# A change to a kernel

A Trainium2 kernel in Tile. Each change is traced through the code before it is run; then its result is given, and at the end why.

## The inputs

From the reference program:

~~~python
D_MODEL = 1024
BATCH = 1
SEQ = 256
DEPTH = 2
GRID_W = 64
CTX_LEN = 256
HEAD_DIM = 64
D_MIX = D_MODEL
CONV_CH = D_MIX // 4
NA_HEADS = (3 * D_MIX // 8) // HEAD_DIM
NA_DIM = NA_HEADS * HEAD_DIM
SW_HEADS = (D_MIX - CONV_CH - NA_DIM) // HEAD_DIM
SW_KV_HEADS = 2
SW_DIM = SW_HEADS * HEAD_DIM
SW_KV_DIM = SW_KV_HEADS * HEAD_DIM
CONV_WIDTH = 3
NA_WIN_R = 8
NA_WIN_C = 16
NA_QB = 16
NA_KB = NA_QB + NA_WIN_C
SW_RADIUS = 128
SW_BLOCK = 128
ROPE_THETA = 10000.0
D_FF = 2816
N_EXPERTS = 8
TOP_K = 2
D_FF_EXPERT = 3584
N_DENSE = (DEPTH + 1) // 2
N_MOE = DEPTH // 2
EPS = 1e-6
NEG_INF = -1e30
Q_SPLITS = [CONV_CH, 2 * CONV_CH, 3 * CONV_CH, 3 * CONV_CH + NA_DIM]
KV_OFF = 3 * CONV_CH + NA_DIM + SW_DIM
KV_SPLITS = [NA_DIM, 2 * NA_DIM, 2 * NA_DIM + SW_KV_DIM]
KV_WIDTH = 2 * NA_DIM + 2 * SW_KV_DIM
D_IN = KV_OFF + KV_WIDTH
kernel_name = "hybrid_ctxprefix_conv_natten_swa_moe"
_drawn_inputs = setup_inputs
def setup_inputs(seed: int = 0) -> dict:
    key = jax.random.key(seed)
    ks = iter(jax.random.split(key, 24))
    def nrm(shape, scale):
        return jax.random.normal(next(ks), shape, jnp.float32) * scale
    return {
        'x': nrm((BATCH, SEQ, D_MODEL), 1.0),
        'c': nrm((BATCH, D_MODEL), 1.0),
        'ctx': nrm((BATCH, CTX_LEN, D_MODEL), 1.0),
        'c_ctx': nrm((D_MODEL,), 1.0),
        'w_ada': nrm((DEPTH, D_MODEL, 6 * D_MODEL), 0.5 * D_MODEL ** -0.5),
        'b_ada': nrm((DEPTH, 6 * D_MODEL), 0.02),
        'g_norm1': 1.0 + nrm((DEPTH, D_MODEL), 0.02),
        'g_norm2': 1.0 + nrm((DEPTH, D_MODEL), 0.02),
        'w_in': nrm((DEPTH, D_MODEL, D_IN), D_MODEL ** -0.5),
        'conv_w': nrm((DEPTH, CONV_WIDTH, CONV_CH), CONV_WIDTH ** -0.5),
        'na_rpb': nrm((DEPTH, NA_HEADS, 2 * NA_WIN_R - 1, 2 * NA_WIN_C - 1), 0.1),
        'sw_sink': nrm((DEPTH, SW_HEADS), 0.5),
        'g_mix': 1.0 + nrm((DEPTH, D_MIX), 0.02),
        'w_out': nrm((DEPTH, D_MIX, D_MODEL), D_MIX ** -0.5),
        'ffn_w_gate': nrm((N_DENSE, D_MODEL, D_FF), D_MODEL ** -0.5),
        'ffn_w_up': nrm((N_DENSE, D_MODEL, D_FF), D_MODEL ** -0.5),
        'ffn_w_down': nrm((N_DENSE, D_FF, D_MODEL), D_FF ** -0.5),
        'w_router': nrm((N_MOE, D_MODEL, N_EXPERTS), D_MODEL ** -0.5),
        'moe_w_gate': nrm((N_MOE, N_EXPERTS, D_MODEL, D_FF_EXPERT), D_MODEL ** -0.5),
        'moe_w_up': nrm((N_MOE, N_EXPERTS, D_MODEL, D_FF_EXPERT), D_MODEL ** -0.5),
        'moe_w_down': nrm((N_MOE, N_EXPERTS, D_FF_EXPERT, D_MODEL), D_FF_EXPERT ** -0.5),
        'g_final': 1.0 + nrm((D_MODEL,), 0.02),
    }
def setup_inputs(seed=0):
    import zlib
    import numpy as np
    out = dict(_drawn_inputs(seed))
    spreads = {}
    factors = {'g_norm1': 3.727,
     'g_norm2': 3.225,
     'na_rpb': 8.0,
     'sw_sink': 8.0,
     'g_mix': 4.162,
     'g_final': 2.737}
    for name, (base, spread) in spreads.items():
        noise = np.random.default_rng([zlib.crc32(name.encode()), seed]).standard_normal(out[name].shape)
        drawn = base * np.exp(spread * noise) if base else spread * noise
        out[name] = __import__('jax').numpy.asarray(drawn.astype(out[name].dtype))
    for name, factor in factors.items():
        out[name] = (out[name] * factor).astype(out[name].dtype)
    return out
~~~

## The kernel

This version passes the check below. Parts that the changes do not touch are left out, as marked.

~~~python
from contextlib import ExitStack
import numpy as np
import concourse.bass as bass
import concourse.tile as tile
from concourse import mybir
from concourse._compat import with_exitstack
F32 = mybir.dt.float32
F32R = mybir.dt.float32r
I32 = mybir.dt.int32
AF = mybir.ActivationFunctionType
OP = mybir.AluOpType
AX = mybir.AxisListType
PSUM = bass.MemoryType.PSUM
D = 1024
KC = D // 128
SEQ = 256
NTOK = 512
# ... lines 18 to 21 left out
NE = 8
# ... lines 23 to 25 left out
SLOTS = 128
# ... lines 27 to 29 left out
WCOLS = 2048
AHEAD = 2
DMA_NS = 2900
LAG_NS = 0
_C_LAYOUT = [("ident", 128), ("sel", 8), ("tri", 128), ("iota", 128), ("tie", 64),
             ("order", 24), ("perm", 128), ("cos", 256), ("sin", 256), ("nam", 64), ("band", 512)]
# ... lines 36 to 42 stand in the diff
    i = np.arange(128)
    c["ident"] = np.eye(128)
    c["tri"] = (i[:, None] < i[None, :]).astype(np.float32)
    perm = np.zeros((128, 128))
    for m in range(128):
        if (m // 16) % 2 == 0:
# ... lines 49 to 67 left out
    c["order"] = np.broadcast_to(np.concatenate([RANK_AT, 32.0 * np.array(GROUPS), e]), (128, 24))
# ... lines 69 to 72 left out
    return np.ascontiguousarray(np.concatenate([np.asarray(c[n], np.float32) for n, _ in _C_LAYOUT], axis=1))
# ... lines 74 to 77 left out
class _Fill:
# ... lines 79 to 81 left out
        self.after = []
# ... lines 83 to 85 left out
    def step(self):
        while self.gens:
            try:
                t = next(self.gens[0])
                for x in self.after:
                    x[0] -= 1
                self.run_after(0)
                return t
            except StopIteration:
                self.gens.pop(0)
        if self.after:
            self.after.pop(0)[1]()
            return 1
        return None
# ... lines 100 to 102 left out
    def pull(self, ns):
# ... lines 104 to 107 left out
        while self.credit > 0:
            t = self.step()
# ... lines 110 to 112 left out
    def need(self, flag):
        while flag not in self.flags:
            assert self.step() is not None, flag
    def drain(self):
        while self.step() is not None:
            pass
class _Tensor:
    def __init__(self, eng):
        self.eng, self.ns = eng, 0.0
    def matmul(self, out, lhsT, rhs, **kw):
        self.ns += max(64, out.free_size()) * (4 if rhs.dtype == F32 else 1) / 2.4 / (4 if lhsT.shape[-1] == 32 else 1)
        return self.eng.matmul(out, lhsT, rhs, **kw)
    def transpose(self, out, in_, ident):
        self.ns += 107
        return self.eng.transpose(out, in_, ident)
class _Stream:
    def __init__(self, nc, units, ahead, now=None):
        self.nc, self.units, self.ahead = nc, units, ahead
        self.pools = []
        self.n_dma = self.n_conv = self.pos = 0
        self.raw, self.H, self.L, self.own = {}, {}, {}, {}
# ... lines 134 to 145 stand in the diff
            t = p[0].tile([128, WCOLS], F32, name=p[6], bufs=p[1])
            self.raw[self.n_dma] = t
            self.own[self.n_dma] = [p, None]
            self.free = max(self.free, self.now()) + DMA_NS
            self.here[self.n_dma] = self.free + LAG_NS
            for dst, src in u["dma"](t):
                self.nc.sync.dma_start(dst, src)
            self.n_dma += 1
    def conv(self, v):
        if v != self.n_conv or v >= self.n_dma:
            return False
        if self.units[v]["conv"]:
            p = min(self.pools, key=lambda p: p[5] - p[4])
# ... lines 159 to 162 left out
            self.H[v] = p[3].tile([128, WCOLS], F32R, name="wH", bufs=p[4])
            self.L[v] = p[3].tile([128, WCOLS], F32R, name="wL", bufs=p[4])
            n = self.units[v]["n"]
            w = self.units[v]["piece"]
            for i in range(0, n, w):
                self.pending.append((v, i, min(w, n - i), i + w >= n))
        self.n_conv += 1
        return True
    def tick(self):
        if not self.pending:
            self.look(self.pos - 1)
        if not self.pending:
            return
        v, i, w, last = self.pending.pop(0)
        s = slice(i, i + w)
        self.nc.scalar.activation(self.H[v][:, s], self.raw[v][:, s], AF.Copy)
        self.nc.vector.tensor_tensor(self.L[v][:, s], self.raw[v][:, s], self.H[v].bitcast(F32)[:, s],
                                     op=OP.subtract)
        if last:
            self.own[v][0][2] -= 1
            self.pump()
    def flush(self):
        while self.pending:
            self.tick()
    def get(self):
        u = self.pos
        self.pos += 1
        self.pump()
        while self.n_conv <= u:
            assert self.conv(self.n_conv)
        while any(p[0] <= u for p in self.pending):
            self.tick()
        self.look(u)
        return u
# ... lines 197 to 202 stand in the diff
    def done(self, u):
        if self.units[u]["conv"]:
            self.own[u][1][5] -= 1
        else:
            self.own[u][0][2] -= 1
        self.pump()
        self.look(u)
@with_exitstack
def tile_hybrid_moe(ctx: ExitStack, tc: tile.TileContext, I, out, dbg=None, stop=None):
# ... lines 212 to 214 left out
    def mpool(name, side=None, space=None, bufs=1):
        kw = {}
        if space is not None:
            kw["space"] = space
        if side is not None:
            kw["side"] = side
        return tc.tile_pool(name=name, bufs=bufs, **kw)
# ... lines 222 to 224 left out
    ringR = ctx.enter_context(mpool("ringR", LEFT))
# ... lines 226 to 235 left out
    def unit(f, conv=True, n=WCOLS, piece=512):
        return {"dma": f, "conv": conv, "n": n, "piece": piece}
    w_ada, w_in, w_out = I["w_ada"], I["w_in"], I["w_out"]
    def ada_unit(s, j, l=0):
        return unit(w2(w_ada[l], 6 * D, s * D + j * 256), conv=False)
    def kv_units(l):
        w = w_in[l]
        return [unit(cat(w2(w, D_IN, 1536, n=768, kc=2, k0=p * 256, width=896),
                         w2(w, D_IN, 2432, n=128, kc=2, k0=p * 256, dst0=768, width=896)), n=1792, piece=896)
                for p in range(4)]
# ... lines 246 to 260 left out
    for l, secs, at in ((0, (2, 3, 4), (0, 0, 0, 0, 0, 0, 0)), (1, (3, 4, 5), (0, 0, 0, 0, 0, 0, 0))):
# ... lines 262 to 267 left out
    def mix_units(l):
        return [w_in_unit(l, it[1]) if it[0] == "w" else ada_unit(it[2], it[3], it[1]) for it in MIX[l]]
    def wout_units(l):
        return [unit(w2(w_out[l], D, j * 256)) for j in range(4)]
    wg0, wu0, wd0 = I["ffn_w_gate"][0], I["ffn_w_up"][0], I["ffn_w_down"][0]
    FHALF = [(0, 12), (12, 10)]
    FFN = []
    ada1 = [("ada", 0, 5, j) for j in range(4)] + [("ada", 1, s_, j) for s_ in range(3) for j in range(4)]
    for hf, (f0, nf) in enumerate(FHALF):
        for j in range(nf // 2):
            FFN.append(("gu", hf, j))
            FFN += [ada1.pop(0) for _ in range(2 if hf == 0 else 1) if ada1]
        for oh in range(2):
            for a in range(0, nf, 4):
                FFN.append(("dn", hf, oh, a))
                FFN += [ada1.pop(0) for _ in range(1) if ada1]
    assert not ada1
    def ffn_units():
        us = []
        for it in FFN:
            if it[0] == "ada":
                us.append(ada_unit(it[2], it[3], it[1]))
            elif it[0] == "gu":
                f0 = FHALF[it[1]][0]
                us += [unit(w2(w, D_FF, (f0 + 2 * it[2]) * 128)) for w in (wg0, wu0)]
            else:
                _, hf, oh, a = it
                f0, nf = FHALF[hf]
                m = min(4, nf - a)
                us.append(unit(w2(wd0, D, oh * 512, n=512, kc=m, k0=(f0 + a) * 128, width=512), n=m * 512))
        return us
    mg, mu, md = I["moe_w_gate"][0], I["moe_w_up"][0], I["moe_w_down"][0]
    def w2_at(srcs, e, pitch, *a, **kw):
        size = srcs.shape[1] * srcs.shape[2]
        def f(t):
            return [(dst, bass.AP(tensor=srcs.tensor, offset=e * size + src.offset, ap=src.ap))
                    for dst, src in w2(srcs[0], pitch, *a, **kw)(t)]
        return f
    who = {0: 0}
    numi = []
    def expert(p):
        if p not in who:
            who[p] = nc.values_load(numi[0][0:1, p:p + 1], engines=[mybir.EngineType.SP], min_val=0, max_val=NE - 1)
        return who[p]
# ... lines 312 to 318 stand in the diff
                v = t.rearrange("p (k b c) -> p k b c", k=kc, b=2)
                out, e = [], expert(p)
                for b, srcs in enumerate((mg, mu)):
                    src = srcs[0][h * kc * 128:(h + 1) * kc * 128, f0:f0 + n].rearrange("(k p) c -> p k c", p=128)
# ... lines 323 to 329 stand in the diff
        prev = None
        for p in range(NE):
            for r, (f0, n) in enumerate(ROUNDS):
                if n < 1024:
                    us += [both(p, f0, n, h) for h in range(n * KC * 2 // WCOLS)]
                else:
                    kc = WCOLS // n
                    for w in (mg, mu):
                        us += [late(w, p, FE, f0, n=n, kc=kc, k0=h * kc * 128, width=n) for h in range(KC // kc)]
                if prev:
                    us += down(*prev)
                prev = (p, r)
        return us + down(*prev)
    def rest_units():
        us = []
        def down(e, b):
            if (e, b) == (NE - 1, NB - 1):
                return [unit(w2(md[e], D, h * 512, n=512, kc=4, k0=b * FB, width=512), piece=1024) for h in range(2)]
            return [unit(w2(md[e], D, 0, n=1024, kc=2, k0=b * FB + h * 256, width=1024), piece=1024)
                    for h in range(2)]
        prev = None
        for e in range(NE):
            for b in range(NB):
                for w in (mg, mu):
                    us += [unit(w2(w[e], FE, b * FB, n=512, kc=4, k0=h * 512, width=512), piece=1024)
                           for h in range(2)]
                if prev:
                    us += down(*prev)
                prev = (e, b)
        return us + down(*prev)
# ... lines 360 to 366 stand in the diff
    hx = ExitStack()
    xpool = hx.enter_context(mpool("xpool", RIGHT))
    xT = xpool.tile([128, KC, NTOK], F32, name="xT")
    hh = ExitStack()
    hpool = hh.enter_context(mpool("hpool", RIGHT))
    hH = hpool.tile([128, KC, NTOK], F32R, name="hH")
# ... lines 373 to 375 left out
    xin = bp.tile([128, 4, D], F32, name="xin")
# ... lines 377 to 382 left out
    C = {}
    o = 0
    cts = []
    for part, pl in ((_C_LAYOUT[:_C_KEEP], cst), (_C_LAYOUT[_C_KEEP:_C_MOE], None), (_C_LAYOUT[_C_MOE:-1], xpool)):
        w = sum(n for _, n in part)
        ct = pl.tile([128, w], F32, name="ct") if pl else None
        cts.append((ct, I["consts"][:, o:o + w]))
        o += w
        if not pl:
            continue
        p = 0
        for n, w in part:
# ... lines 395 to 406 left out
    ident = C["ident"]
# ... lines 408 to 439 left out
        for _ in range(3):
# ... lines 441 to 466 left out
        for i, kc in enumerate(kcs):
# ... lines 468 to 479 left out
    def halves_of(t, n):
        parts = [t[:, i, hs(v)] for i in range(n) for v in range(2)]
# ... lines 482 to 485 left out
        for kc in range(KC):
# ... lines 487 to 508 left out
        for _ in range(n):
            next(gen, None)
    def residual(l, g, items, sqa, pl):
        add = None
        for kc, ps, v in items:
# ... lines 514 to 537 left out
        raw = st.raw[u].rearrange("p (k c) -> p k c", c=256)
        for kc in range(KC):
# ... lines 540 to 552 left out
        mp = big_tile()
# ... lines 554 to 588 left out
    for kc in range(KC):
# ... lines 590 to 596 left out
    def layer_mixer(l, rb, pulls, lead):
# ... lines 598 to 674 left out
        if l == 0:
# ... lines 676 to 684 left out
            for p in range(4):
                u = st.get()
                HL = kv_views(u)
# ... lines 688 to 704 left out
        else:
# ... lines 706 to 711 left out
            us = [st.get()]
            HL = [kv_views(us[0])]
# ... lines 714 to 744 left out
            for p in (2, 3):
                u = st.get()
                HL = kv_views(u)
# ... lines 748 to 779 left out
        def prep(kind, h):
            fill.need((l, "na", h // 2) if kind == "na" else (l, "swk"))
            r, c = (h % 2, h // 2) if kind == "na" else (h, 3)
            hi, lo = rows_of(r)
# ... lines 784 to 805 left out
        def q_parts(heads, src, s, scale):
            for r, h in enumerate(heads):
                hi, lo = rows_of(r)
                act.activation(qp[h][hi, s], src[hi, :], AF.Copy, scale=scale)
            for r, h in enumerate(heads):
                hi, lo = rows_of(r)
# ... lines 812 to 874 left out
        class Grp:
# ... lines 876 to 893 left out
            def finish(self):
                cols = slice(self.half * 192, (self.half + 1) * 192)
                yt = ytok[self.kind]
                y = self.y.rearrange("p (a b d) -> p a b d", a=2, b=3)
                r = self.ri.rearrange("p (a b) -> p a b", b=3).unsqueeze(3).to_broadcast([128, 2, 3, HD])
                dve.tensor_tensor(yt[:, self.t0:self.t0 + 2, cols].rearrange("p a (b d) -> p a b d", d=HD), y, r,
                                  op=OP.mult)
                for t in (self.t0, self.t0 + 1):
                    j = (t - self.t0) * 192
                    act.activation(self.y[:, j:j + 192], yt[:, t, cols], AF.Square,
                                   accum_out=ssq[self.kind][:, self.half, t:t + 1])
# ... lines 905 to 928 left out
        def stage_a(i):
            kind, typ, h, qb, g, col, first, lastu = units_[i]
# ... lines 931 to 978 left out
        def stage_c(i):
# ... lines 980 to 983 left out
            PT = ap.tile([128, 4, 128], F32, name="PT", bufs=2)
# ... lines 985 to 992 left out
        def stage_d(i):
            kind, typ, h, qb, g, col, first, lastu = units_[i]
            PT = stt.pop(i)
# ... lines 996 to 1065 left out
                po["ps"] = [big_tile(), big_tile(), bank(5)]
# ... lines 1067 to 1110 left out
        for _ in range(4):
# ... lines 1112 to 1168 left out
        for _ in range(1 if last else 2):
# ... lines 1170 to 1175 left out
        for _ in range(1 if last else 2):
# ... lines 1177 to 1208 left out
    for n, it in enumerate(FFN):
# ... lines 1210 to 1212 left out
        elif it[0] == "gu":
            _, hf, j = it
            sg = fp.tile([128, 2, NTOK], F32, name="sg", bufs=2)
            ps = [None] * 4
            if n == 0:
                us = [st.get(), st.get()]
# ... lines 1219 to 1241 left out
        else:
            _, hf, oh, a = it
            nf = FHALF[hf][1]
# ... lines 1245 to 1274 left out
    us = [st.get(), st.get()]
    ada_second()
    def last_mm(v, oc, i):
        s, sl = hs(v), slice(oc * 128, (oc + 1) * 128)
        nf = FHALF[1][1]
# ... lines 1280 to 1284 left out
    bufs = [halves_of(fp.tile([128, 2, NTOK], F32, name="sg", bufs=2), 2), []], [None, []]
# ... lines 1286 to 1315 left out
    rp = ctx.enter_context(mpool("route", LEFT))
# ... lines 1317 to 1333 left out
    def route_sum(lgs):
        ps = RT["sum"] = s_tile()
        for kc in range(KC):
            pe.matmul(ps[:, 2 * NE:3 * NE], modT[1][:, 3, kc, 0:1].to_broadcast([128, 128]), wr[:, kc, :], start=kc == 0,
                      stop=kc == KC - 1)
        act.activation(wrB, ps[:, 2 * NE:3 * NE], AF.Copy)
        for t in range(2):
            pe.matmul(ps[:, t * NE:(t + 1) * NE], lgs[:, t * 128:(t + 1) * 128], C["sel"], start=True, stop=True)
    def route_rows():
        for t in range(2):
            for q in range(2):
                ps = bank(6 + t) if q else (bank(5), big_tile())[t]
                for c in range(4):
                    pe.transpose(ps[:, c * 128:(c + 1) * 128], xT[:, 4 * q + c, t * 128:(t + 1) * 128], ident)
                act.activation(RT["acc"][:, t, q * 512:(q + 1) * 512], ps, AF.Copy)
# ... lines 1349 to 1354 left out
    ctm = m1.tile([128, 344], F32, name="ctm")
    pool.tensor_copy(ctm, btile[:, 512:856])
    C["tri"], iota, C["tie"] = ctm[:, 0:128], ctm[:, 128:256], ctm[:, 256:320]
    rank_at, room, number = (ctm[:, 320 + i * 8:328 + i * 8] for i in range(3))
    for x in (bigx, hh, hx):
        x.close()
# ... lines 1361 to 1366 stand in the diff
    st.pump()
    main = ExitStack()
    mp = main.enter_context(mpool("moe2", LEFT))
    mpg = ctx.enter_context(mpool("mpg", space=PSUM))
    mps = main.enter_context(mpool("mpn", space=PSUM))
    scratch = mp.tile([128, 4, 2, SLOTS], F32, name="hT", bufs=2).rearrange("p a b c -> p (a b c)")
    used = [0]
    def small(*shape):
# ... lines 1375 to 1378 left out
        return x.rearrange(f"p ({' '.join(names)}) -> p {' '.join(names)}", **dict(zip(names, shape)))
    acc = RT["acc"]
    g2row = m1.tile([128, D], F32, name="g2row")
    XH = m1.tile([128, 2, D], F32R, name="XH")
    XL = m1.tile([128, 2, D], F32R, name="XL")
# ... lines 1384 to 1386 left out
    def gtile():
        return mpg.tile([128, 512], F32, name="ga", bufs=2)
    def x_part(i, low):
        t, s = i % 2, slice((i // 2) * 512, (i // 2 + 1) * 512)
        if low:
            dve.scalar_tensor_tensor(XL[:, t, s], acc[:, t, s], r[:, t:t + 1], XH.bitcast(F32)[:, t, s], op0=OP.mult,
                                     op1=OP.subtract)
        else:
            act.activation(XH[:, t, s], acc[:, t, s], AF.Copy, scale=r[:, t:t + 1])
    def route(pos, c0, n=2):
        pm = m1.tile([128, 2, 2, SLOTS], F32R, name="PM", bufs=2)
        at = iota.unsqueeze(1).to_broadcast([128, n, SLOTS])
        for t in range(2):
            dve.tensor_tensor(pm[:, t, 0:n], pos[:, t, c0:c0 + n].unsqueeze(2).to_broadcast([128, n, SLOTS]), at,
                              op=OP.is_equal)
        return pm
# ... lines 1403 to 1431 left out
    posp, gatp = (m1.tile([128, 2, NE], F32, name=n) for n in ("posp", "gatp"))
    numi.append(m1.tile([128, NE], I32, name="numi"))
    slots = m1.tile([128, NE], F32, name="slots")
    resti = m1.tile([128, 1], I32, name="resti")
    def ranking():
        key = small(NE)
# ... lines 1438 to 1441 left out
        dve.tensor_tensor(gt8, key.unsqueeze(1).to_broadcast(sq8), key.unsqueeze(2).to_broadcast(sq8), op=OP.is_gt)
        dve.tensor_tensor(eq8, key.unsqueeze(1).to_broadcast(sq8), key.unsqueeze(2).to_broadcast(sq8), op=OP.is_equal)
# ... lines 1444 to 1447 left out
        at = small(NE, NE)
        dve.tensor_tensor(at, rank.unsqueeze(1).to_broadcast(sq8), rank_at.unsqueeze(2).to_broadcast(sq8), op=OP.is_equal)
        dve.tensor_tensor(eq8, at, number.unsqueeze(1).to_broadcast(sq8), op=OP.mult)
# ... lines 1451 to 1468 left out
        dve.tensor_tensor(cnt, cnt, slots, op=OP.subtract)
# ... lines 1470 to 1477 left out
    def rows(mp, dt):
        return [mp.tile([128, D], dt, name=n) for n in ("YH", "YL")]
    def final_norm(mp, gf):
        ssf = mp.tile([128, 2, 2], F32, name="ssf")
        o = rows(mp, F32)
        for h in range(2):
            s = slice(h * 512, (h + 1) * 512)
# ... lines 1485 to 1491 left out
        r = rstd(mp, ss, 2, 1.0 / D, "fin")
        for t in range(2):
            act.activation(o[t][:, 0:512], o[t][:, 0:512], AF.Copy, scale=r[:, t:t + 1])
            dve.scalar_tensor_tensor(o[t][:, 512:D], acc[:, t, 512:D], r[:, t:t + 1], gf[:, 512:D], op0=OP.mult,
                                     op1=OP.mult)
            nc.sync.dma_start(out[0, t * 128:(t + 1) * 128, :], o[t])
    def load_gain(mp, name):
        gf = mp.tile([128, KC, SLOTS], F32, name=name, bufs=3).rearrange("p a b -> p (a b)")
        pool.dma_start(gf, bass.AP(tensor=I["g_final"].tensor, offset=I["g_final"].offset, ap=[[0, 128], [1, D]]))
        return gf
    class Jobs(list):
        def step(self):
            while self:
                try:
                    next(self[0])
                    return
                except StopIteration:
                    self.pop(0)
        def drain(self):
            while self:
                self.step()
    def placed_pass(mp, mps):
        xg, PT, PM = {}, {}, {}
        gsl = mp.tile([128, NE], F32, name="gsl")
        part = {p: i for i, ps in enumerate(PARTS) for p in ps}
        def banks(name, n):
            return [mps.tile([128, 512], F32, name=f"{name}{b}", bufs=1) for b in range((n + 1) // 2)]
# ... lines 1519 to 1525 stand in the diff
                for dd in range(2):
                    o = slice(dd * w, (dd + 1) * w)
                    for t in range(2):
                        for X in (XH, XL):
                            pe.matmul(ps[:, o], X[:, t, (d + dd) * 128:(d + dd + 1) * 128], PM[k][:, t, 0:n],
                                      start=t == 0 and X is XH, stop=t == 1 and X is XL)
                pv = ps[:, 0:2 * w].rearrange("p (d e s) -> p d e s", d=2, e=n)
                for i, p in enumerate(ps_):
# ... lines 1534 to 1540 stand in the diff
                yield
        def backs(k):
            pf, ps_ = PM[k].bitcast(F32), PARTS[k]
            w = len(ps_) * SEQ
            pt = mp.tile([128, 2, SEQ], F32R, name="PTm", bufs=2)
            ps = gtile()
            for i in range(len(ps_)):
                for t in range(2):
                    pe.transpose(ps[:, i * 256 + t * 128:i * 256 + (t + 1) * 128], pf[:, t, i, :], ident)
            act.activation(pt.rearrange("p e t -> p (e t)")[:, 0:w], ps[:, 0:w], AF.Copy)
            yield
            ps = gtile()
            for i, p in enumerate(ps_):
                PT[p] = pt[:, i]
                for t in range(2):
                    pe.matmul(ps[:, i:i + 1], pf[:, t, i, :], gatp[:, t, p:p + 1], start=t == 0, stop=t == 1)
            dve.tensor_copy(gsl[:, ps_[0]:ps_[0] + len(ps_)], ps[:, 0:len(ps_)])
            yield
        jobs = Jobs()
        dn = {}
        def finish(p):
            n = GROUPS[p]
            Y = rows(mp, F32R)
# ... lines 1564 to 1569 stand in the diff
                        dve.tensor_tensor(y[32 * g:32 * g + 32, q % 2 * 256:(q % 2 + 1) * 256], dn[p][g // 2][i, (g % 2) * 256:(g % 2 + 1) * 256],
                                          g2row[i, s], op=OP.mult)
                s = slice(h * 512, (h + 1) * 512)
                act.activation(Y[0][r, s], y[r, :], AF.Copy, scale=gsl[r, p:p + 1])
                dve.scalar_tensor_tensor(Y[1][r, s], y[r, :], gsl[r, p:p + 1], Y[0].bitcast(F32)[r, s], op0=OP.mult,
                                         op1=OP.subtract)
                yield
            for h in range(2):
                s = slice(h * 512, (h + 1) * 512)
                for t in range(2):
                    ps = gtile()
                    for i in range(2):
                        pe.matmul(ps, PT[p][r, t * 128:(t + 1) * 128], Y[i][r, s], start=i == 0, stop=i == 1)
                    dve.tensor_tensor(acc[:, t, s], ps, acc[:, t, s], op=OP.add)
                    yield
        def proj(p, r, name):
            n, wq = GROUPS[p], ROUNDS[r][1] // 4
            out = banks(name, n)
            kcs = WCOLS // (4 * wq)
            for h in range(KC // kcs):
                u = st.get()
                w = st.raw[u].rearrange("p (k c) -> p k c", c=4 * wq)
                for k in range(kcs):
                    kc = h * kcs + k
                    for g in range(n):
                        o = slice((g % 2) * wq, (g % 2 + 1) * wq)
                        for j in range(4):
                            pe.matmul(out[g // 2][32 * j:32 * j + 32, o], xg[p][:, kc, 32 * g:32 * g + 32],
# ... lines 1598 to 1606 stand in the diff
            kcs = WCOLS // (8 * wq)
            for h in range(KC // kcs):
                u = st.get()
                w = st.raw[u].rearrange("p (k b c) -> p k b c", k=kcs, b=2)
                for k in range(kcs):
                    kc = h * kcs + k
                    for g in range(n):
                        o = slice((g % 2) * 2 * wq, (g % 2 + 1) * 2 * wq)
                        for j in range(4):
                            pe.matmul(out[g // 2][32 * j:32 * j + 32, o], xg[p][:, kc, 32 * g:32 * g + 32],
# ... lines 1617 to 1628 stand in the diff
                ps = gtile()
                for g in gs:
                    for c in range(nc_):
                        i = (g % 2) * nc_ + c
                        pe.transpose(ps[:, i * 128:(i + 1) * 128], h[:, i * 128:(i + 1) * 128], ident)
                src = ps[:, 0:len(gs) * wq].rearrange("p (g c s) -> p g c s", c=nc_, s=SLOTS)
                dst = hT[:, 2 * b:2 * b + len(gs), 0:nc_, :]
                if b:
                    dve.tensor_copy(dst, src)
                else:
                    act.activation(dst, src, AF.Copy)
            return hT
# ... lines 1641 to 1646 stand in the diff
                u = st.get()
                w = st.raw[u].rearrange("p (k c) -> p k c", c=D)
                for k in range(2):
                    f = h * 2 + k
                    j, c = f // nc_, f % nc_
                    for g in range(n):
                        o = slice((g % 2) * 256, (g % 2 + 1) * 256)
                        for q in range(4):
                            pe.matmul(dn[p][g // 2][32 * q:32 * q + 32, o], hT[:, g, c, 32 * j:32 * j + 32],
# ... lines 1656 to 1661 stand in the diff
                jobs[:0] = [finish(p)]
        def hidden(p, r, gs, us):
            n, wq = GROUPS[p], ROUNDS[r][1] // 4
            out = []
            for b, u in enumerate(us):
                w = min(2, n - 2 * b) * wq
                h = mp.tile([128, 512], F32, name=f"h{b}", bufs=1)
                dve.tensor_tensor(h[:, 0:w], u[:, 0:w], gs[b][:, 0:w], op=OP.mult)
                out.append(h)
            return out
        def hidden_both(p, r, ps):
            n, wq = GROUPS[p], ROUNDS[r][1] // 4
            out = []
            for b, x in enumerate(ps):
                m = min(2, n - 2 * b)
                v = x[:, 0:m * 2 * wq].rearrange("p (g b c) -> p g b c", b=2, c=wq)
                sg = mp.tile([128, 512], F32, name=f"sg{b}", bufs=1)[:, 0:m * wq].rearrange("p (g c) -> p g c", c=wq)
                h = mp.tile([128, 512], F32, name=f"h{b}", bufs=1)
                act.activation(sg, v[:, :, 0, :], AF.Silu)
                dve.tensor_tensor(h[:, 0:m * wq].rearrange("p (g c) -> p g c", c=wq), v[:, :, 1, :], sg, op=OP.mult)
                out.append(h)
            return out
        def gated(p, r, us):
            n, wq = GROUPS[p], ROUNDS[r][1] // 4
            out = []
            for b, u in enumerate(us):
                w = min(2, n - 2 * b) * wq
                sg = mp.tile([128, 512], F32, name=f"sg{b}", bufs=1)
                act.activation(sg[:, 0:w], u[:, 0:w], AF.Silu)
                out.append(sg)
            return out
        PM[0] = pm0
        run(gather(0))
        ranking()
        def gate_row():
            for q in range(2):
                ps = gtile()
                bcast_rows(ps, modT[1][:, 5, q * 4:(q + 1) * 4, 0], 4)
                act.activation(g2row[:, q * 512:(q + 1) * 512], ps, AF.Copy)
                yield
        jobs += [gate_row(), backs(0)]
# ... lines 1703 to 1713 stand in the diff
                else:
                    gs = gated(p, r, proj(p, r, "g"))
                    hT = transp(*prev) if prev else None
                    hs_ = hidden(p, r, gs, proj(p, r, "u"))
                if prev:
                    down(prev[0], prev[1], hT)
                prev = (p, r, hs_)
        jobs.drain()
        down(prev[0], prev[1], transp(*prev))
        jobs.drain()
    placed_pass(mp, mps)
    final_norm(mp, load_gain(mp, "xg"))
    main.close()
    early.close()
    mp = ctx.enter_context(mpool("moe3", LEFT))
    mps = ctx.enter_context(mpool("mps", space=PSUM))
    def rest_pass(st, off):
        pso = mp.tile([128, 2, NE], F32, name="pso")
        dve.tensor_tensor(pso, posm, slots.unsqueeze(1).to_broadcast([128, 2, NE]), op=OP.subtract)
        if off:
            dve.tensor_scalar(pso, pso, float(-off), None, op0=OP.add)
        PM, PT, xg = {}, {}, {}
        YH = rows(mp, F32R)
        gsl = mp.tile([128, NE], F32, name="gsl")
        def gather(p):
            for e in (2 * p, 2 * p + 1):
                xg[e] = [mp.tile([128, KC, SLOTS], F32R, name=f"xg{n}", bufs=3) for n in "HL"]
            for d in range(KC):
                ps = gtile()
                for t in range(2):
                    for X in (XH, XL):
                        pe.matmul(ps[:, 0:256], X[:, t, d * 128:(d + 1) * 128], PM[p][:, t],
                                  start=t == 0 and X is XH, stop=t == 1 and X is XL)
                v = mp.tile([128, 512], F32, name="y32", bufs=2)[:, 0:256]
                dve.tensor_scalar(v, ps[:, 0:256], Amod[1][1][:, d, 0:1], modT[1][:, 3, d, 0:1], op0=OP.mult, op1=OP.add)
                for i in range(2):
                    H, L = (xg[2 * p + i][hl][:, d, :] for hl in range(2))
                    vi = v[:, i * 128:(i + 1) * 128]
                    act.activation(H, vi, AF.Copy)
                    dve.tensor_tensor(L, vi, H.bitcast(F32), op=OP.subtract)
                yield
        def backs(p):
            pf = PM[p].bitcast(F32)
            PT[p] = mp.tile([128, 2, SEQ], F32R, name="PTm", bufs=2)
            ps = gtile()
            for j in range(4):
                pe.transpose(ps[:, j * 128:(j + 1) * 128], pf[:, j % 2, j // 2, :], ident)
            act.activation(PT[p].rearrange("p e t -> p (e t)"), ps, AF.Copy)
            yield
            ps = gtile()
            for i in range(2):
                for t in range(2):
                    pe.matmul(ps[:, i:i + 1], pf[:, t, i, :], gates[:, t, 2 * p + i:2 * p + i + 1], start=t == 0,
                              stop=t == 1)
            dve.tensor_copy(gsl[:, 2 * p:2 * p + 2], ps[:, 0:2])
            yield
        PM[0] = route(pso, 0)
        jobs = [backs(0)]
# ... lines 1772 to 1787 left out
        def finish(e):
            y = [gated(e, n) for n in range(2)]
            yield
            for n in range(2):
                y_parts(y[n], n)
                yield
        def scatter(e, hs_=(0, 1)):
# ... lines 1795 to 1803 left out
        def transp(e, b, h):
            ps = mps.tile([128, 512], F32, name="tr", bufs=1)
            for c in range(4):
                pe.transpose(ps[:, c * 128:(c + 1) * 128], h[:, c * 128:(c + 1) * 128], ident)
            if (e, b) == (NE - 1, NB - 1):
                two = mp.tile([128, KC, SLOTS], F32R, name="xgH", bufs=3)
                hTH, hTL = two[:, 0:4, :], two[:, 4:8, :]
            else:
                hTH = mp.tile([128, 4, SLOTS], F32R, name="hTH", bufs=1)
                hTL = mp.tile([128, 4, SLOTS], F32R, name="hTL", bufs=1)
            act.activation(hTH.rearrange("p a b -> p (a b)"), ps, AF.Copy)
            dve.tensor_tensor(hTL.rearrange("p a b -> p (a b)"), ps, hTH.bitcast(F32).rearrange("p a b -> p (a b)"),
                              op=OP.subtract)
            return hTH, hTL
        def down(e, b, hT):
            if b == 0:
                yps[e] = [mps.tile([128, 512], F32, name=f"d{h}", bufs=1) for h in range(2)]
            for half in range(2):
                u = st.get()
                H, L = (T[u].rearrange("p (k c) -> p k c", c=1024) for T in (st.H, st.L))
# ... lines 1824 to 1834 left out
        def down_last(e, hT):
            for n in range(2):
                u = st.get()
                H, L = (T[u].rearrange("p (k c) -> p k c", c=512) for T in (st.H, st.L))
# ... lines 1839 to 1849 left out
        def proj(e, tag, lead=None, quiet=False):
# ... lines 1851 to 1853 left out
            for half in range(2):
                u = st.get()
                H, L = (T[u].rearrange("p (k c) -> p k c", c=512) for T in (st.H, st.L))
# ... lines 1857 to 1868 left out
        prev = None
        for e in range(NE):
            for b in range(NB):
                g = proj(e, "g", gather(0) if e + b == 0 else None)
                sg = mp.tile([128, 512], F32, name="sgm", bufs=1)
                act.activation(sg, g, AF.Silu)
                job()
                hT = transp(*prev) if prev else None
# ... lines 1877 to 1886 left out
                prev = (e, b, h)
# ... lines 1888 to 1895 left out
        st2.pools = [[*q[:2], 0, q[3], q[4], 0, q[6]] for q in again]
# ... lines 1897 to 1912 left out
    arrays, I = {}, {}
# ... lines 1914 to 1916 left out
        I[name] = nc.dram_tensor(f"in_{name}_dram", a.shape, mybir.dt.from_np(a.dtype), kind="ExternalInput").ap()
# ... lines 1918 to 1923 left out
~~~

## The check

Each version is built for the chip and then run in the instruction-level simulator with its race detector on. The run must end, and the outputs must be finite and agree with the reference within bounds. A version can fail by a data race, a semaphore race, a deadlock, NaN or inf, wrong values, a read of memory that it has not written, or a refusal by the build. The simulator fills memory that was never written with NaN and refuses most reads of bytes that still belong to an earlier tile. Tile gives a tile its slot at its first write; tiles of one tag take their slots in the order in which the code first writes them, while other ready work may be reordered; a deadlock over slots is found when the kernel is built.

## Change 1, to the kernel above

~~~diff
--- before.py
+++ after.py
@@ -36,7 +36,8 @@
 _C_KEEP, _C_MOE = 2, 6
 RANK_AT = (0, 4, 2, 5, 1, 6, 3, 7)
 GROUPS = (3, 2, 3, 2, 4, 2, 3, 2)
-PARTS = ((0,), (1, 2), (3, 4), (5, 6), (7,))
+PARTS = ((0,), (1, 2), (3,), (4,), (5,), (6, 7))
+SPLIT = GROUPS.index(4)
 ROUNDS = ((0, 1024), (1024, 1024), (2048, 1024), (3072, 512))
 def _constants():
     c = {}
@@ -134,12 +135,18 @@
         self.pending = []
         self.now = now or (lambda: 0.0)
         self.free, self.here = 0.0, {}
+        self.near = self.lent = None
+    def lend(self, tags, lo, hi):
+        self.lent = (tags, lo, hi)
     def add_pool(self, pool, bufs, wpool=None, wbufs=0, tag="raw"):
         self.pools.append([pool, bufs, 0, wpool, wbufs, 0, tag])
     def pump(self):
         while self.n_dma < len(self.units):
             u = self.units[self.n_dma]
-            p = min(self.pools, key=lambda p: p[2] - p[1])
+            pools = self.pools
+            if self.lent and self.n_dma >= self.lent[1] - 6 and self.n_conv < self.lent[2]:
+                pools = [p for p in pools if p[6] not in self.lent[0]]
+            p = min(pools, key=lambda p: p[2] - p[1])
             if p[2] >= p[1]:
                 return
             p[2] += 1
@@ -197,6 +204,8 @@
     def look(self, u):
         while self.n_conv < len(self.units):
             if sum(self.units[v]["conv"] for v in range(u + 1, self.n_conv)) >= self.ahead:
+                break
+            if self.near and self.units[self.n_conv]["conv"] and self.n_conv > u + self.near:
                 break
             if self.here.get(self.n_conv, float("inf")) > self.now() or not self.conv(self.n_conv):
                 break
@@ -312,7 +321,7 @@
     def moe_units():
         us = []
         def late(srcs, p, *a, **kw):
-            return unit(lambda t: w2_at(srcs, expert(p), *a, **kw)(t), conv=False)
+            return unit(lambda t: w2_at(srcs, expert(p), *a, **kw)(t), conv=p == SPLIT, piece=1024)
         def both(p, f0, n, h):
             kc = WCOLS // (2 * n)
             def f(t):
@@ -323,7 +332,7 @@
                     out.append((v[:, :, b, :], bass.AP(tensor=srcs.tensor, ap=src.ap,
                                                        offset=e * (srcs.shape[1] * srcs.shape[2]) + src.offset)))
                 return out
-            return unit(f, conv=False)
+            return unit(f, conv=p == SPLIT, piece=1024)
         def down(p, r):
             f0, n = ROUNDS[r]
             return [late(md, p, D, 0, n=1024, kc=2, k0=f0 + h * 256, width=1024) for h in range(n // 256)]
@@ -360,7 +369,9 @@
     units = []
     for p, kv in enumerate(kv_units(0)):
         units += [ada_unit(1, p), ada_unit(0, p), kv]
-    units += mix_units(0) + wout_units(0) + ffn_units() + kv_units(1) + mix_units(1) + wout_units(1) + moe_units()
+    units += mix_units(0) + wout_units(0) + ffn_units() + kv_units(1) + mix_units(1) + wout_units(1)
+    n_moe = len(units)
+    units += moe_units()
     st = _Stream(nc, units, 1, lambda: pe.ns)
     st.add_pool(ringR, 4, ringW, 2)
     fill = _Fill()
@@ -1361,6 +1372,9 @@
     again = [list(q) for q in st.pools]
     for tag in ("wH", "wL"):
         st.add_pool(ringW, 2, tag=tag)
+    both_parts = [i for i in range(n_moe, len(units)) if units[i]["conv"]]
+    st.lend(("wH", "wL"), both_parts[0], both_parts[-1] + 1)
+    st.near = 2
     early = ExitStack()
     st.add_pool(early.enter_context(mpool("ringQ", LEFT)), 3)
     st.now = lambda: float("inf")
@@ -1519,7 +1533,11 @@
         def gather(k):
             ps_, n = PARTS[k], len(PARTS[k])
             for p in ps_:
-                xg[p] = mp.tile([128, KC, SLOTS], F32, name="xg", bufs=3)
+                if p == SPLIT:
+                    xg[p] = [mp.tile([128, KC, SLOTS], F32R, name="xg", bufs=3) for _ in range(2)]
+                    whole = mp.tile([128, KC, SLOTS], F32, name="YH")
+                else:
+                    xg[p] = mp.tile([128, KC, SLOTS], F32, name="xg", bufs=3)
             w = n * SLOTS
             for d in range(0, KC, 2):
                 ps = gtile()
@@ -1534,7 +1552,13 @@
                     s = slice(0, GROUPS[p] * 32)
                     for dd in range(2):
                         a, b = Amod[1][1][:, d + dd, 0:1], modT[1][:, 3, d + dd, 0:1]
-                        if (dd if n == 1 else i) == 0:
+                        if p == SPLIT:
+                            v = whole[:, d + dd, :]
+                            H, L = (x[:, d + dd, :] for x in xg[p])
+                            dve.tensor_scalar(v, pv[:, dd, i, :], a, b, op0=OP.mult, op1=OP.add)
+                            act.activation(H, v, AF.Copy)
+                            dve.tensor_tensor(L, v, H.bitcast(F32), op=OP.subtract)
+                        elif (dd if n == 1 else i) == 0:
                             act.activation(xg[p][:, d + dd, s], pv[:, dd, i, s], AF.Identity, bias=b, scale=a)
                         else:
                             dve.tensor_scalar(xg[p][:, d + dd, s], pv[:, dd, i, s], a, b, op0=OP.mult, op1=OP.add)
@@ -1564,6 +1588,13 @@
             r = slice(0, 32 * n)
             for h in range(2):
                 y = mp.tile([128, 512], F32, name=f"sg{h}", bufs=1)
+                s = slice(h * 512, (h + 1) * 512)
+                if p == SPLIT:
+                    dve.scalar_tensor_tensor(y, dn[p][h], gsl[:, p:p + 1], g2row[:, s], op0=OP.mult, op1=OP.mult)
+                    act.activation(Y[0][:, s], y, AF.Copy)
+                    dve.tensor_tensor(Y[1][:, s], y, Y[0].bitcast(F32)[:, s], op=OP.subtract)
+                    yield
+                    continue
                 for g in range(n):
                     for q in (2 * h, 2 * h + 1):
                         i, s = slice(32 * q, 32 * q + 32), slice(q * 256, (q + 1) * 256)
@@ -1598,9 +1629,70 @@
                                       w[:, k, j * wq:(j + 1) * wq], start=kc == 0 and g % 2 == 0, stop=kc == KC - 1,
                                       skip_group_check=True)
                 st.done(u)
+                st.tick()
+                st.tick()
                 if h % 2:
                     jobs.step()
             return out
+        def parts(u, n):
+            return [T[u].rearrange("p (k c) -> p k c", c=n) for T in (st.H, st.L)]
+        def three(ps, x, c, w, s, first, final):
+            for i, (a, b) in enumerate(((0, 0), (0, 1), (1, 0))):
+                pe.matmul(ps, x[a][:, c, :], w[b][:, s[0], s[1]], start=first and i == 0, stop=final and i == 2)
+        def proj_split(p, r, name):
+            n = ROUNDS[r][1]
+            pair = n < 1024
+            out = banks(name, 4)
+            w_ = max(n, 1024)
+            for h in range(KC * w_ // WCOLS):
+                u = st.get()
+                w = parts(u, w_)
+                for k in range(WCOLS // w_):
+                    kc = h * (WCOLS // w_) + k
+                    for b in range(2):
+                        three(out[b], xg[p], kc, w, (k, slice(b * 512, (b + 1) * 512)), kc == 0, kc == KC - 1)
+                    st.tick()
+                st.done(u)
+                if h % 2:
+                    jobs.step()
+            return out
+        def hidden_split(g, u):
+            out = []
+            for b in range(len(u)):
+                sg = mp.tile([128, 512], F32, name=f"sg{b}", bufs=1)
+                h = mp.tile([128, 512], F32, name=f"h{b}", bufs=1)
+                act.activation(sg, g[b], AF.Silu)
+                out.append((h, sg))
+            return out
+        def transp_split(hs_):
+            hT = [mp.tile([128, KC, SLOTS], F32R, name="hT", bufs=2) for _ in range(2)]
+            for b, h in enumerate(hs_):
+                ps = gtile()
+                for c in range(4):
+                    pe.transpose(ps[:, c * 128:(c + 1) * 128], h[:, c * 128:(c + 1) * 128], ident)
+                pv = ps.rearrange("p (c s) -> p c s", s=SLOTS)
+                H, L = (x[:, 4 * b:4 * b + 4, :] for x in hT)
+                act.activation(H, pv, AF.Copy)
+                dve.tensor_tensor(L, pv, H.bitcast(F32), op=OP.subtract)
+            return hT
+        def down_split(p, r, hT):
+            nf = ROUNDS[r][1] // 128
+            if r == 0:
+                dn[p] = banks("d", 4)
+            for h in range(nf // 2):
+                u = st.get()
+                w = parts(u, D)
+                for k in range(2):
+                    f = h * 2 + k
+                    for b in range(2):
+                        three(dn[p][b], hT, f, w, (k, slice(b * 512, (b + 1) * 512)), r + f == 0,
+                              r == len(ROUNDS) - 1 and f == nf - 1)
+                    st.tick()
+                st.done(u)
+                if h % 2:
+                    jobs.step()
+            if r == len(ROUNDS) - 1:
+                jobs[:0] = [finish(p)]
         def proj_both(p, r):
             n, wq = GROUPS[p], ROUNDS[r][1] // 4
             out = banks("g", n)
@@ -1617,12 +1709,16 @@
                                       w[:, k, :, j * wq:(j + 1) * wq], start=kc == 0 and g % 2 == 0,
                                       stop=kc == KC - 1, skip_group_check=True)
                 st.done(u)
+                st.tick()
+                st.tick()
                 if h % 2:
                     jobs.step()
             return out
         def transp(p, r, hs_):
             n, wq = GROUPS[p], ROUNDS[r][1] // 4
             nc_ = wq // 128
+            if p == SPLIT:
+                return transp_split(hs_)
             hT = mp.tile([128, 4, 2, SLOTS], F32, name="hT", bufs=2)
             for b, h in enumerate(hs_):
                 gs = range(2 * b, min(n, 2 * b + 2))
@@ -1641,6 +1737,8 @@
         def down(p, r, hT):
             n, nf = GROUPS[p], ROUNDS[r][1] // 128
             nc_ = nf // 4
+            if p == SPLIT:
+                return down_split(p, r, hT)
             if r == 0:
                 dn[p] = banks("d", n)
             for h in range(nf // 2):
@@ -1656,6 +1754,8 @@
                                       w[:, k, q * 256:(q + 1) * 256], start=r + f == 0 and g % 2 == 0,
                                       stop=r == len(ROUNDS) - 1 and f == nf - 1, skip_group_check=True)
                 st.done(u)
+                st.tick()
+                st.tick()
                 if h % 2:
                     jobs.step()
             if r == len(ROUNDS) - 1:
@@ -1703,11 +1803,23 @@
         prev = None
         for p in range(NE):
             k = part[p] + 1
-            if p == PARTS[part[p]][-1] and k < len(PARTS):
-                PM[k] = route(posp, PARTS[k][0], len(PARTS[k]))
-                jobs += [gather(k), backs(k)]
             for r in range(len(ROUNDS)):
-                if ROUNDS[r][1] < 1024:
+                if r == 1 and p == PARTS[part[p]][-1] and k < len(PARTS):
+                    PM[k] = route(posp, PARTS[k][0], len(PARTS[k]))
+                    jobs += [gather(k), backs(k)]
+                if p == SPLIT:
+                    ps = proj_split(p, r, "g")
+                    if ROUNDS[r][1] < 1024:
+                        ps, us = ps[0:1], ps[1:2]
+                    pairs = hidden_split(ps, ps)
+                    hT = transp(*prev)
+                    if ROUNDS[r][1] >= 1024:
+                        us = proj_split(p, r, "u")
+                    hs_ = []
+                    for x, (h, sg) in zip(us, pairs):
+                        dve.tensor_tensor(h, x, sg, op=OP.mult)
+                        hs_.append(h)
+                elif ROUNDS[r][1] < 1024:
                     ps = proj_both(p, r)
                     hT = transp(*prev)
                     hs_ = hidden_both(p, r, ps)
~~~

### Trace

1. The hunks in order.
   - `PARTS` becomes six parts, with p=4 alone; `SPLIT = GROUPS.index(4)` = 4.
   - `_Stream` gains `lend`/`near`; `pump` filters out pools tagged wH/wL, and `look` has a new break.
   - `late`/`both` units for p=4 get `conv=True`, piece 1024.
   - `n_moe` marks the first MoE unit; `lend` and `near = 2` are set after the wH/wL raw pools are added.
   - `gather` allocates two F32R "xg" tiles plus `whole` under tag "YH".
   - `finish` gains a split branch (tags sg0/sg1, YH, YL).
   - `proj_split`, `hidden_split`, `transp_split` and `down_split` are new (banks g, u, d, ga; tags sg, h, hT).
   - `st.tick()` calls are added.
   - The part switch moves from before r=0 to r==1.

2. Unit order against consumption. For p=4, r<3, the list holds 4 gate units, 4 up units, then the previous down. `proj_split(p, r, "g")` takes KC*1024//2048 = 4 units, "u" takes 4, then `down`. For r=3, `both` emits 512*8*2//2048 = 4 units laid out (k=2, b=2, c=512). `parts(u, 1024)` then makes columns 0:512 gate and 512:1024 up, so `ps[0:1], ps[1:2]` are right. `down_split` takes nf//2 = 4, 4, 4, 2 units. The counts match.

3. Slots of "xg" (3). Write order: p0→s0, p1→s1, p2→s2, p3→s0, p4 H→s1, p4 L→s2, p5→s0, p6→s1, p7→s2. p4's tiles are written in jobs added at p=3, r=1, after all p1 and p2 projections; p6 and p7 are written during p=5, after p4. Each old tile has its last reader earlier in code.

4. Does every gather finish before its expert starts? From p=3, r=1 the steps are 4 (g, u) + 2 (down) for r=1, the same for r=2, then 2+2 for r=3: 16. The queue then holds `finish(2)` (2+4 yields), `gather(3)` (4) and `backs(3)` (2): 12. The split versions step at the same rate (4 units give 2 steps). p=4 and p=5 have the same budget. So xg[4] is complete in time, and no gather is still open when the next `finish` is put at the front.

5. That matters for "YH", which has one slot. `whole` is first written in `gather(3)`, behind `finish(2)`, whose Y reads are all issued by then. `finish(3)` enters at p=4, r=0, after the last read of `whole`. There is no interleaving of the two.

6. "PTm" and "PM" have two slots with six parts. `backs(3)` reuses part 1's PTm, last read by `finish(2)`; that job entered at p=3, r=0, ahead of the r=1 jobs. `backs(4)` follows `finish(3)`, and `backs(5)` follows `finish(4)`. The move to `r == 1` is what gives this order. PM[3] replaces PM[1], and PM[4] replaces PM[2], whose `backs` ran an expert earlier.

7. Tags sg0/sg1 have one slot each: could `finish` write its y while a Silu result is waiting for the up projection? `finish(3)` enters after p=4's r=0 down. The next steps are the two in `proj_split(4, 1, "g")`, exactly the two y yields, before `hidden_split` writes sg. `finish(4)` takes the two steps of `proj(5, 1, "g")`; its branch yields once per h. Closed by the step count.

8. `hidden_split` calls `mp.tile` for h before `transp(*prev)` reads the old h. The slot is given at first write, which is `dve.tensor_tensor(h, x, sg, op=OP.mult)`, after `transp`. Both hT slots go to H and L; `down` of the earlier round was issued before, so both are released. `nf=4` in r=3 reads only c 0..3, which b=0 wrote.

9. PSUM. `banks(name, 4)` gives two tiles, as before; total tags are g, u, d and ga at two each, 8 banks. `three` starts only with i=0 at the first kc, over one whole 512-column bank; no second group opens in that bank. This keeps the Trainium skill's `first_mm` rule for accumulation groups. dn[3] is read in p=4, r=1's g projection, before `banks("d", 4)` is first written.

10. New operands. `scalar_tensor_tensor(y, dn[p][h], gsl[:, p:p + 1], g2row[:, s], ...)` has one PSUM tensor, within the Trainium skill's limit of one PSUM tensor input for VectorE. `tensor_tensor(L, pv, H.bitcast(F32))` likewise. GROUPS[4]*32 = 128, and all rows of gsl, g2row and dn are written.

11. Stream, beginning. Raw tiles under wH/wL stop at unit lo-7, since filtering starts at `self.n_dma >= self.lent[1] - 6`. `conv(lo)` needs n_conv ≤ u+2, so u ≥ lo-2; every unit up to lo-7 is done. The wH slots are thus freed by earlier code. The remaining raw pools (ringR 4 and ringQ 3 among them) still admit the next unit in `get`. With `ahead` = 1, at most u and one later unit hold H/L, which fits wbufs 2.

12. Stream, end: can a raw DMA take a wH slot between `conv(hi-1)` and the first write of H[hi-1]? That would put the raw tile before H in tag order and make a cycle. The last two conv units, hi-2 and hi-1, are down(4,3), after 8 unconverted units of p=5. For u = hi-3 and n_conv = hi-1, `look` counts one converted unit ahead and breaks. So `conv(hi-1)` runs in `get` of hi-2, at its closing `self.look(u)`, after its `pump`. Next comes the first `st.tick()` in `down_split`, which writes piece 0 of H and L without pumping. Only the second tick is `last` and pumps.

13. That pump puts raws into wH and wL behind H[hi-2] and H[hi-1]. The DMA on the sync queue waits for their matmuls. hi-2's are already issued, and hi-1's need only the tick writes, with raw data loaded earlier. No later sync DMA feeds them, so no cycle exists.

14. Values. H·H + H·L + L·H drops only the low-low term. x and h are split as value and remainder, and Y is rebuilt from two parts through the one-hot PT. No tag grows in size, so no space sum is needed. Lines 159 to 162, the converter's slot accounting, are left out.

15. Weighing: no fault was followed to a failure. The riskiest access is the raw DMA into the lent wH/wL slots as the split ends, closed by the `get` order (`self.look(u)` last) and the tick that writes H before any pump. The forecast is that the version passes.

Verdict before the run: it passes the check (chance of passing: 82 in 100).

### Result

The version passed the check. It also gave the right result on a Trainium2 chip.

## Why change 1 passed

A near version deadlocked:

~~~text
DeadlockException: Deadlock detected!
Tile xg_12212 (needed by I-12224, InstTensorScalarPtr from kernel.py::1564) is waiting for a slot of tag 'xg' (without tag= or offset=, a tile's tag is its name) of pool 'moe2' (bufs=3); all of that tag's slots are held by xg_11218, xg_11219, xg_12211.
Tile raw_12244 (needed by I-12245, InstDMACopy from kernel.py::159) is waiting for a slot of tag 'raw' (without tag= or offset=, a tile's tag is its name) of pool 'ringR' (bufs=4); all of that tag's slots are held by raw_11933, raw_11953, raw_12187, raw_12208.
If the tiles on a line above must be live at the same time, raise bufs= for their tag or give some of them another tag.
[cut]
~~~

From that version to this one:

~~~diff
--- before.py
+++ after.py
@@ -37,5 +37,5 @@
 RANK_AT = (0, 4, 2, 5, 1, 6, 3, 7)
 GROUPS = (3, 2, 3, 2, 4, 2, 3, 2)
-PARTS = ((0,), (1, 2), (3,), (4,), (5, 6), (7,))
+PARTS = ((0,), (1, 2), (3,), (4,), (5,), (6, 7))
 SPLIT = GROUPS.index(4)
 ROUNDS = ((0, 1024), (1024, 1024), (2048, 1024), (3072, 512))
~~~

The tightest place is the tag "xg": three slots, while p=4 alone takes two, `xg[p] = [mp.tile([128, KC, SLOTS], F32R, name="xg", bufs=3) for _ in range(2)]`. While p=4 runs, H and L stay held until its last projection, so only the slot that p=3 leaves is free. `PARTS = ((0,), (1, 2), (3,), (4,), (5,), (6, 7))` lets the jobs queued at p=4, r=1 gather p=5 only. The tiles of p=6 and p=7 are gathered during p=5, when both of p=4's slots are released.

The near version had `(5, 6), (7,)`. Its gather during p=4 needed two slots. The message fits: xg_11218 and xg_11219 are likely p=4's H and L, xg_12211 is p=5, and xg_12212, wanted by an InstTensorScalarPtr, is p=6. That instruction matches `dve.tensor_scalar(xg[p][:, d + dd, s], ...)`, which serves i = 1 of a two-expert part. It waits for p=4's projections still to come, which the code issues after it; the raw_12244 line is likely a consequence.

The rule comes from the code's slot counts and the stated check: a tile takes its slot at first write, and a cycle over slots is found at build. The simulator and the chip run both passed.

The trace in hindsight. Step 3 decided it: its slot order, with p=6 and p=7 written during p=5, is what the near version lacked. Step 4's count recounts correctly: 16 steps against 12 yields.

Step 6 is false in "whose `backs` ran an expert earlier": `backs(1)` runs in p=0, three experts before PM[3] is routed, and `backs(2)` in p=2, two before PM[4]. The safety conclusion stands.

Steps 11 to 13 lean on the converter's slot accounting, left out as step 14 says. The passing build settles that no slot cycle remains there, and the passing runs settle the values for these inputs.

To carry over. When one expert's tile in a prefetch ring becomes two, count, for each group gathered ahead, the slots still held by the running expert plus every tile the group writes, and compare with `bufs`.
